# A change to a kernel

A Trainium2 kernel in raw Bass. Each change is traced through the code before it is run; then its result is given, and at the end why.

## The inputs

From the reference program:

~~~python
D_MODEL = 1024
BATCH = 1
SEQ = 512
DEPTH = 2
DEC_BATCH = 8
DEC_SEQ = 1
PAST_LEN = 2048
PAGE_SIZE = 128
N_BRANCH = 4
BRANCH_WIDTH = D_MODEL // 2
SC_CONV_W = 3
CF_CONV_W = 31
N_HEADS = 8
N_KV_HEADS = 2
HEAD_DIM = 64
GROUP = N_HEADS // N_KV_HEADS
WINDOW = 128
ATTN_BLOCK = 128
ROPE_THETA = 10000.0
GLA_HEADS = 4
GLA_DK = 64
GLA_DV = BRANCH_WIDTH // GLA_HEADS
GLA_GATE_RANK = 16
GLA_GATE_NORM = 16.0
GLA_CHUNK = 64
D_FF = -(-8 * D_MODEL // (3 * 256)) * 256
NEG_INF = -1e30
RMS_EPS = 1e-6
LN_EPS = 1e-5
IN_SPLITS = (BRANCH_WIDTH, BRANCH_WIDTH, BRANCH_WIDTH,
             BRANCH_WIDTH, BRANCH_WIDTH,
             N_HEADS * HEAD_DIM, N_KV_HEADS * HEAD_DIM, N_KV_HEADS * HEAD_DIM,
             GLA_HEADS * GLA_DK, GLA_HEADS * GLA_DK, GLA_HEADS * GLA_DV,
             GLA_HEADS * GLA_DV, GLA_GATE_RANK,
             N_BRANCH * D_MODEL)
IN_WIDTH = sum(IN_SPLITS)
IN_SPLIT_POINTS = tuple(int(s) for s in np.cumsum(IN_SPLITS)[:-1])
~~~

The reference program's inputs, by name, type and shape:

~~~text
x_prompt: float32 [1, 512, 1024]
x_sample: float32 [8, 1, 1024]
cache_swa_k: float32 [2, 8, 128, 2, 64]
cache_swa_v: float32 [2, 8, 128, 2, 64]
state_sconv: float32 [2, 8, 2, 512]
state_cconv: float32 [2, 8, 30, 512]
state_gla: float32 [2, 8, 4, 64, 128]
norm_mix: float32 [2, 1024]
w_in: float32 [2, 1024, 8976]
conv_short: float32 [2, 3, 512]
conv_conf: float32 [2, 31, 512]
conv_conf_b: float32 [2, 512]
conf_ln_g: float32 [2, 512]
conf_ln_b: float32 [2, 512]
q_norm: float32 [2, 64]
k_norm: float32 [2, 64]
attn_sinks: float32 [2, 8]
w_gla_gate: float32 [2, 16, 256]
b_gla_gate: float32 [2, 256]
gla_norm: float32 [2, 128]
w_branch: float32 [2, 4, 512, 1024]
w_out: float32 [2, 1024, 1024]
norm_ffn: float32 [2, 1024]
w_ffn_in: float32 [2, 1024, 5632]
w_ffn_out: float32 [2, 2816, 1024]
~~~

## The kernel

This version passes the check below. Parts that the changes do not touch are left out, as marked.

~~~python
from contextlib import ExitStack
import numpy as np
import concourse.bass as bass
from concourse import mybir
F32 = mybir.dt.float32
F32R = mybir.dt.float32r
BF16 = mybir.dt.bfloat16
U32 = mybir.dt.uint32
ALU = mybir.AluOpType
ACT = mybir.ActivationFunctionType
AX = mybir.AxisListType.X
P = 128
D_MODEL = 1024
SEQ = 512
DEPTH = 2
NS = 8
T = SEQ + NS
TH = T // 2
BW = 512
KD = D_MODEL // P
KB = BW // P
HEAD = 64
GROUP = 4
NKV = 2
WIN = 128
CHUNK = 64
NCHUNK = SEQ // CHUNK
NBLK = SEQ // P
D_FF = 2816
FC = D_FF // P
FA = 12
FB = FC - FA
W1, W2 = 3, 31
RMS_EPS, LN_EPS = 1e-6, 1e-5
NEG = -1e30
C_SCH, C_SCB, C_SCC, C_CFA, C_CFB = 0, 512, 1024, 1536, 2048
C_AQ, C_AK, C_AV, C_GQ, C_GK, C_GV, C_GG, C_GA, C_GATE = 2560, 3072, 3200, 3328, 3584, 3840, 4352, 4864, 4880
SLOTS = []
def _add(kind, *chunks):
    for c in chunks:
        SLOTS.append((kind, c))
# ... lines 42 to 51 left out
def _gate_steps(r):
    for half in range(2):
        _add(("gate", r), *range(4 * half, 4 * half + 4))
        _add(("branch", r), *range(4 * half, 4 * half + 4))
# ... lines 56 to 64 left out
NSLOT = len(SLOTS)
FIRST = {}
for _n, _k in enumerate(SLOTS):
    FIRST.setdefault(_k[0], _n)
S_AQ, S_AV, S_SCH, S_GATE_A, S_GQ, S_GA, S_GATE_C, S_GATE_B, S_GATE_D = (
    FIRST[k] for k in ("aq", "av", "sch", ("gate", 0), "gq", "ga", ("gate", 2), ("gate", 1), ("gate", 3)))
TILE_OF = []
# ... lines 72 to 82 left out
TILES_MIX = _t
TILE_LEN = [1024] * TILES_MIX
for _t in TILE_OF[S_GA][0]:
    TILE_LEN[_t] = 512
LAST_USE = {t: n for n, (ts, _) in enumerate(TILE_OF) for t in ts}
TILE_LEN += [1024] * 2
UNITS_MIX = TILES_MIX // 2
UNITS_O = KD // 2
UNITS = UNITS_MIX + UNITS_O + FA + KD + FB + KD
N_O = NSLOT
# ... lines 93 to 96 left out
T_O = TILES_MIX
T_F1A = T_O + KD
T_F2A = T_F1A + 2 * FA
T_F1B = T_F2A + 2 * KD
T_F2B = T_F1B + 2 * FB
ATT0 = S_AV + 7
ATT = [ATT0 + 3 * n for n in range(NBLK * NKV)]
SATT = S_AV + 4
G_VT, G_Z, G_KDT, G_U = S_GA + 1, S_GA + 3, S_GA + 8, S_GA + 10
LN0 = S_GA + 14
G_A = [S_GA + 18 + 2 * b for b in range(NBLK)]
G_S = [S_GA + 27, S_GA + 31]
G_N = S_GA + 33
TAPS = [(c, w) for p in (0, 2) for w in range(W2) for c in (p, p + 1)]
TAPS_AT = {}
_left = len(TAPS)
for _n, _m in [(n, 4) for n in range(4, 7)] + [(n, 4) for n in range(8, 17)] + [(n, 1) for n in range(17, 42)] \
        + [(n, 3) for n in range(42, 55)] + [(n, 2) for n in range(55, LN0)]:
    TAPS_AT[_n] = min(_m, _left)
    _left -= TAPS_AT[_n]
assert _left == 0, _left
PAR = {}
_at = 0
for _name, _w in (("gmix", KD), ("gffn", KD), ("cs", KB * W1), ("cc", KB * W2), ("ccb", KB), ("lng", KB), ("lnb", KB),
# ... lines 121 to 123 left out
NPAR = _at
CST = {}
# ... lines 126 to 130 left out
NCST = _at
def constants():
# ... lines 133 to 137 left out
    ang = np.tile(ang.T, (4, 1))
    q = np.arange(P)
    def put(name, v):
        a, b = CST[name]
        c[:v.shape[0], a:b] = v
# ... lines 143 to 159 left out
    tt = np.arange(T)
    scanm = np.tile(((tt % CHUNK != 0) & (tt < SEQ)).astype(np.float32), (P, 1))
    return c, glam, scanm
def build(nc, wt, xt, par, cst, glam_d, scan_d, kc, vc, scst, ccst, gst,
          yt, o_sc, o_scs, o_cc, o_ccs, o_k, o_ks, o_v, o_vs, o_g, o_gs, xres):
    ctx = ExitStack()
    with ctx:
        at = [2048]
        def place(name, shape, dt=F32, offset=None):
            size = int(np.prod(shape[1:])) * mybir.dt.size(dt)
            off = at[0] if offset is None else offset
            if offset is None:
                at[0] += (size + 31) // 32 * 32
            return nc.alloc_sbuf_tensor_at(name, list(shape), dt, offset=off)
        SL = T * 4
        raw = place("raw", [P, 2, 2048])
        whi = place("whi", [P, 4, 1024], F32R)
        wlo = place("wlo", [P, 4, 1024], F32R)
# ... lines 178 to 185 left out
        tmp = place("tmp", [P, 3, T])
        ssum = place("ssum", [P, T])
        base = at[0]
        x = place("x", [P, KD, T])
        prob = place("prob", [P, GROUP, 2 * P], offset=base)
        probt = place("probt", [P, 2, GROUP * P], offset=base + 2 * SL)
        sprob = place("sprob", [NS, NS, P], offset=base + 4 * SL)
        vs = place("vs", [P, NS, P], offset=base + 6 * SL)
        gv = place("gv", [P, 4, T], offset=base)
        vtok = place("vtok", [P, NBLK, 4 * P], offset=base + 4 * SL)
        cfu = place("cfu", [P, KB, W2 - 1 + SEQ])
        cacc = place("cacc", [P, KB, T])
        cfs = place("cfs", [P, KB, NS, W2])
        base = at[0]
        at[0] += 12 * SL
        q = place("q", [P, GROUP, T], offset=base)
        kt = place("kt", [P, T], offset=base + 4 * SL)
        vt = place("vt", [P, T], offset=base + 5 * SL)
        vb = place("vb", [P, NBLK, P], offset=base + 6 * SL)
        kts = place("kts", [P, NS, P], offset=base + 7 * SL)
        sh = place("sh", [P, NCHUNK, 2, P], offset=base)
        gq = place("gq", [P, 2, T], offset=base + 4 * SL)
        s0 = place("s0", [P, NS, P], offset=base + 6 * SL)
        gg = place("gg", [P, 4, T], offset=base + 8 * SL)
        mlo = place("mlo", [P, KD, T], F32R, offset=base)
        base = at[0]
        at[0] += 24 * SL
        ohi = [place(f"ohi{i}", [P, KB, T], F32R, offset=base + 8 * i * SL) for i in range(2)]
        olo = [place(f"olo{i}", [P, KB, T], F32R, offset=base + (8 * i + 4) * SL) for i in range(2)]
# ... lines 215 to 221 left out
        mhi = place("mhi", [P, KD, T], F32R, offset=base + 8 * SL)
# ... lines 223 to 229 left out
        def sm(a, b, rows=P):
            return small[0:rows, a:b]
# ... lines 232 to 235 left out
        gdecs = [sm(68 + 8 * p, 76 + 8 * p) for p in range(2)]
# ... lines 237 to 241 left out
        def cst_(name, rows=P):
            a, b = CST[name]
            return cs[0:rows, a:b]
        def par_(name, i=0, n=1, rows=P):
            a = PAR[name][0] + i
            return pr[0:rows, a:a + n]
        cosm, sinm, ident, ones = cst_("cos"), cst_("sin"), cst_("ident"), cst_("ones")
        acc = ctx.enter_context(nc.psum_tensor("acc", [P, 2, 2, 512], F32))
        m4 = ctx.enter_context(nc.psum_tensor("m4", [P, 4, 512], F32))
        def acc_of(slot):
            return acc[:, slot, :, 0:TH]
        def halves(ap):
            return ap.rearrange("p (a n) -> p a n", a=2)
        def m_halves(b):
            return m4[:, b:b + 2, 0:TH]
        def column(t, j):
            if isinstance(j, int):
                return t[:, j]
            return t[:, bass.ds(j, 1)].rearrange("p a n -> p (a n)")
        sems = []
        def sem(name):
            s = ctx.enter_context(nc.semaphore(name))
            sems.append(s)
            return s
        raw_in = [sem("raw_in0"), sem("raw_in1")]
        names = """hi_done lo_done acc_done acc_out
            cst_in par_in x_in x_out kts_in vs_in conv_in s0_in vnew_in kv_out sc_out cf_out s0_out outs
            xhi_done xlo_done ss_mm rstd_ln rstd_done ss_done
            e_done o_hi o_split m_hi m_split
            qk_sq qk_ss qk_ln qk_rn qk_n qk_rot qk_out
            v_t v_copied s_q s_scores s_sub s_exp s_p s_t s_tc s_pv s_out
            a_s a_max a_exp a_p a_t a_tc a_o a_out
            gv_t gv_c g_z g_abs g_log g_scan g_e1 g_e2 g_gap g_e3 g_prep g_kdt g_kdc g_u g_state
# ... lines 275 to 280 left out
            def __init__(self, eng, order):
                self.eng, self.order, self.count = eng, order, {}
            def __call__(self, ins, name=None):
                name = name or self.order
                self.count[name] = self.count.get(name, 0) + 1
                ins.then_inc(s[name], 1)
                self.last = name, self.count[name]
                return self.last
            def settled(self):
                self.need(self.last)
            def need(self, *points):
                for name, value in points:
                    self.eng.wait_ge(s[name], value)
        with nc.Block() as block:
            @block.sync
            def _(sp):
                sp.dma_start(x[:], xt).then_inc(s["x_in"], 16)
                sp.dma_start(cs[:], cst).then_inc(s["cst_in"], 16)
                sp.dma_start(glam[:], glam_d).then_inc(s["cst_in"], 16)
                sp.dma_start(scanm[:], scan_d).then_inc(s["cst_in"], 16)
                sp.wait_ge(s["cst_in"], 48)
            @block.vector
            def _(dve):
                v = Steps(dve, "vec_order")
                v(nc.vector.memset(small[:], 0.0))
                dve.wait_ge(s["x_in"], 16)
                at_ = v(nc.vector.tensor_tensor(ssum[:], x[:, 0], x[:, 0], ALU.mult))
                for k in range(1, KD):
                    if k >= 2:
                        v.need(at_)
                    sq = v(nc.vector.tensor_tensor(tmp[:, k % 2], x[:, k], x[:, k], ALU.mult))
                    v.need(sq)
                    at_ = v(nc.vector.tensor_tensor(ssum[:], ssum[:], tmp[:, k % 2], ALU.add))
                v.need(at_)
        nc.all_engine_barrier(sems_to_clear=range(first_sem.num, last_sem.num + 1))
        with nc.Fori(0, DEPTH) as layer:
            with nc.Block() as block:
                @block.sync
                def _(sp):
                    def unit(u, e, width):
                        if not (isinstance(u, int) and u < 2):
                            sp.wait_ge(s["lo_done"], u * 2 - 2)
                        sp.dma_start(raw[:, e, 0:width], wt[bass.ds(layer * UNITS + u, 1), :, 0:width]
                                     .rearrange("a p n -> (a p) n")).then_inc(raw_in[e], 16)
                    def units(first, last, width):
                        with sp.Fori(0, (last - first) // 2) as i:
                            for e in range(2):
                                unit(i * 2 + (first + e), e, width)
# ... lines 329 to 335 left out
                def _(pe):
                    def product(out, a_hi, a_lo, b_hi, b_lo, first, last):
                        for n, (a, b) in enumerate(((a_lo, b_hi), (a_hi, b_lo), (a_hi, b_hi))):
                            for h in range(2):
                                ins = nc.tensor.matmul(out[:, h], a, b[:, h * TH:h * TH + TH],
                                                       start=first and n == 0, stop=last and n == 2)
                        return ins
                    def tile_ready(t):
                        pe.wait_ge(s["lo_done"], t + 1)
                    def sum_over_channels(bank, operands, name, k_ready=None):
                        n = len(operands)
                        for k, o in enumerate(operands):
                            for h in range(2):
                                ins = nc.tensor.matmul(m4[:, bank + h, 0:TH], ones, o[:, h * TH:h * TH + TH],
                                                       start=k == 0, stop=k == n - 1)
                        ins.then_inc(s[name], 1)
                    def side(n):
# ... lines 353 to 509 left out
                                        ins = nc.tensor.matmul(m4[:, hh, p * P:p * P + P], gk[r, p, b * P:b * P + P],
                                                               gq[r, p, b * P:b * P + P], start=True, stop=True)
                                ins.then_inc(s["ga_a"], 1)
                        for p in range(2):
                            if n == G_S[p]:
                                pe.wait_ge(s["gs_v"], p + 1)
                                pe.wait_ge(s["s0_in"], 16 * (p + 1))
                                if p == 0:
                                    pe.wait_ge(s["ga_out"], NBLK)
                                else:
                                    pe.wait_ge(s["gs_s"], 1)
                                for hh in range(2):
                                    h = 2 * p + hh
# ... lines 523 to 526 left out
                                                         start=True, stop=True)
                                for hh in range(2):
                                    r = slice(hh * HEAD, hh * HEAD + HEAD)
                                    nc.tensor.matmul(m4[:, 2 + hh, 0:NS], ones[r], sa[r, p * NS:p * NS + NS],
                                                     start=True, stop=True)
                                    for b in range(NS):
                                        ins = nc.tensor.matmul(m4[:, 2 + hh, NS + b:NS + b + 1], s0[r, b],
                                                               gq[r, p, SEQ + b:SEQ + b + 1], start=True, stop=True)
                                ins.then_inc(s["gs_mm"], 1)
                        h = n - G_N
                        if 0 <= h < 4:
                            pe.wait_ge(s["gn_sq"], h + 1)
                            if h == 0:
# ... lines 540 to 545 left out
                    for n, (kind, c) in enumerate(SLOTS):
# ... lines 547 to 550 left out
                        if isinstance(kind, tuple) and kind[0] == "branch":
                            i, buf = order[kind[1]], kind[1] in (1, 2)
                            for k in range(KB):
                                if c == 0:
                                    pe.wait_ge(s["o_split"], 4 * i + k + 1)
                                w = slice(off + k * P, off + k * P + P)
                                ins = product(acc_of(n % 2), whi[:, tiles[0] % 4, w], wlo[:, tiles[0] % 4, w],
                                              ohi[buf][:, k], olo[buf][:, k], k == 0, k == KB - 1)
                        else:
                            per = KD // len(tiles)
                            for k in range(KD):
# ... lines 562 to 565 left out
                                ins = product(acc_of(n % 2), whi[:, t, w], wlo[:, t, w], xhi[:, k], xlo[:, k],
                                              k == 0, k == KD - 1)
                        ins.then_inc(s["acc_done"], 1)
                        side(n)
                    def whole(n, t, e, bh, bl, ready=None, first=0):
                        pe.wait_ge(s["acc_out"], n - 1)
                        tile_ready(t)
                        ts = (e + first) % 4
                        for k in range(KD):
                            if ready is not None:
                                pe.wait_ge(s[ready], k + 1 + (KD if ready == "xlo_done" else 0))
                            w = slice(k * P, k * P + P)
                            ins = product(acc_of(e % 2), whi[:, ts, w], wlo[:, ts, w], bh[:, k], bl[:, k],
                                          k == 0, k == KD - 1)
                        ins.then_inc(s["acc_done"], 1)
                    pe.wait_ge(s["acc_out"], N_O)
                    for e in range(4):
                        whole(N_O + e, T_O + e, e, mhi, mlo, "m_split" if e == 0 else None, T_O)
                    with pe.Fori(1, KD // 4) as i:
                        for e in range(4):
                            whole(i * 4 + (N_O + e), i * 4 + (T_O + e), e, mhi, mlo, None, T_O)
                    def ffn_in(n0, t0, count, first_half):
                        whole(n0, t0, 0, xhi, xlo, "xlo_done" if first_half else None, t0)
                        if first_half:
                            pe.wait_ge(s["ss_done"], KD)
                            sum_over_channels(0, [ssum], "ss_mm")
                        for e in range(1, 4):
                            whole(n0 + e, t0 + e, e, xhi, xlo, None, t0)
                        with pe.Fori(1, count // 2) as i:
                            for e in range(4):
                                whole(i * 4 + (n0 + e), i * 4 + (t0 + e), e, xhi, xlo, None, t0)
                    def ffn_out(n0, t0, count, before):
                        half = count // 2
                        def chunk(n, t, e, ready):
                            pe.wait_ge(s["acc_out"], n - 1)
                            tile_ready(t + 1)
                            for k in range(count):
                                if ready:
                                    pe.wait_ge(s["h_lo"], before + k + 1)
                                ts = (2 * e + k // half + t0) % 4
                                w = slice((k % half) * P, (k % half) * P + P)
                                ins = product(acc_of(e), whi[:, ts, w], wlo[:, ts, w], hhi[:, k], hlo[:, k],
                                              k == 0, k == count - 1)
                            ins.then_inc(s["acc_done"], 1)
                        for e in range(2):
                            chunk(n0 + e, t0 + 2 * e, e, e == 0)
# ... lines 612 to 619 left out
                def _(a):
                    st = Steps(a, "act_order")
                    def act(out, in_, func=ACT.Copy, name=None, **kw):
                        return st(nc.scalar.activation(out, in_, func, **kw), name)
                    def load(out, in_, name):
                        a.dma_start(out, in_).then_inc(s[name], 16)
                    def of(d):
                        n = len(d.shape)
                        v = d[bass.ds(layer, 1)]
                        names = " ".join("abcdef"[:n - 1])
                        return v.rearrange(f"z {names} -> (z a) {' '.join('bcdef'[:n - 2])}")
                    def hi(e, ts, length, count=None, free=None, off=0):
                        if count is not None:
                            a.wait_ge(raw_in[e], count)
                        if free is not None:
                            a.wait_ge(s["acc_done"], free)
                        nc.scalar.activation(whi[:, ts, 0:length], raw[:, e, off:off + length], ACT.Copy)\
                            .then_inc(s["hi_done"], 1)
                    def mix_hi(t):
                        hi((t // 2) % 2, t % 4, TILE_LEN[t], 16 * (t // 4 + 1) if t % 2 == 0 else None,
                           LAST_USE[t - 4] + 1 if t >= 4 else None, (t % 2) * 1024)
                    def rsqrt(out, in_, scale, eps, first, last):
                        st.need(act(out, in_, ACT.Ln, first, scale=scale, bias=eps))
                        act(out.rearrange("p a n -> p (a n)"), out.rearrange("p a n -> p (a n)"), ACT.Exp, last,
                            scale=-0.5)
                    def sigmoid(out, in_, name):
                        st.need(act(out, in_, ACT.Exp, scale=-1.0))
                        st.need(act(out, out, ACT.Ln, bias=1.0))
                        act(out, out, ACT.Exp, name, scale=-1.0)
# ... lines 649 to 660 left out
                    def side(n):
# ... lines 662 to 679 left out
                        if n == SATT:
                            a.wait_ge(s["v_t"], 1)
                            act(vb[:].rearrange("p b n -> p (b n)"), m4[:, 0], name="act_order")
                            st.need(act(vnew, m4[0:NS, 1, 0:P], name="v_copied"))
                            a.wait_ge(s["vs_in"], 16)
                            for b in range(NS):
                                load(vs[WIN - 1:WIN, b], vnew[b:b + 1], "vnew_in")
                        if n == SATT + 1:
# ... lines 688 to 691 left out
                            a.wait_ge(s["s_q"], 1)
                            a.wait_ge(s["vnew_in"], 16 * NS)
                            load(of(o_k), kt[:, SEQ - WIN:SEQ], "kv_out")
                            load(of(o_v), vt[:, SEQ - WIN:SEQ], "kv_out")
# ... lines 696 to 715 left out
                        c = n - (ATT[-1] + 5)
                        if 0 <= c < KB:
                            if c == 0:
                                st.need(("a_out", 8))
                                a.wait_ge(s["s_out"], 2)
                                a.wait_ge(s["kv_out"], 64)
                                load(s0[:], gst_of(0), "s0_in")
                            act(ohi[1][:, c], q[:, c], name="o_hi")
                        if n == G_VT + 1:
                            a.wait_ge(s["gv_t"], 1)
                            for b in range(NBLK):
                                act(vtok[:, b], m4[:, b], name="gv_c" if b == NBLK - 1 else None)
                        for p in range(2):
# ... lines 729 to 748 left out
                        if n == LN0 + 1:
                            a.wait_ge(s["ln_xc"], 1)
                            a.wait_ge(s["cf_out"], 32)
                            for c in range(KB):
                                act(cfu[:, c, 0:T], cacc[:, c], ACT.Square, "ln_sq" if c == KB - 1 else None)
                        if n == LN0 + 3:
                            a.wait_ge(s["ln_var"], 1)
                            rsqrt(halves(tmp[:, 0]), m_halves(0), 1.0 / BW, LN_EPS, None, "ln_r")
                        if n == LN0 + 4:
                            for c in range(KB):
                                a.wait_ge(s["ln_y"], c + 1)
                                sigmoid(cfu[:, c, 0:T], cacc[:, c], "ln_e")
                        for b in range(NBLK):
                            if n == G_A[b] + 2:
                                a.wait_ge(s["ga_o"], b + 1)
                                for hh in range(2):
                                    act(gv[:, hh:4:2, b * P:b * P + P],
                                        m4[:, 2 + hh, 0:256].rearrange("p (h n) -> p h n", h=2),
                                        name="ga_out" if hh else None)
                        if n == S_GATE_B:
                            a.wait_ge(s["acc_done"], S_GATE_B)
                            for c in range(KB):
                                a.wait_ge(s["ln_o"], c + 1)
                                act(ohi[1][:, c], cacc[:, c], name="o_hi")
                        if n == G_S[0] + 2:
                            a.wait_ge(s["gs_s"], 1)
                            load(gs_out_of(0), s0[:], "s0_out")
                            a.wait_ge(s["s0_out"], 16)
                            load(s0[:], gst_of(1), "s0_in")
                        if n == G_S[1] + 2:
                            a.wait_ge(s["gs_s"], 2)
                            load(gs_out_of(1), s0[:], "s0_out")
                        h = n - (G_N + 1)
                        if 0 <= h < 4:
                            a.wait_ge(s["gn_mm"], h + 1)
                            if h:
                                a.wait_ge(s["gn_o"], h)
                            else:
# ... lines 787 to 797 left out
                        if 0 <= h < 4:
                            a.wait_ge(s["gn_o"], h + 1)
                            act(ohi[0][:, h], gv[:, h], name="o_hi")
                            if h == 3:
                                a.wait_ge(s["o_split"], 16)
                                load(x[:], xres, "x_in")
                    def o_g_of():
                        return o_g[bass.ds(layer, 1)].rearrange("z p c n -> (z p) c n")
                    def gst_of(p):
                        return gst[bass.ds(layer, 1), p].rearrange("z p b n -> (z p) b n")
                    def gs_out_of(p):
                        return o_gs[bass.ds(layer, 1), p].rearrange("z p b n -> (z p) b n")
                    def gla_tmp(p):
                        return (tmp[:, 2], ge[:]) if p == 0 else (tmp[:, 0], tmp[:, 1])
# ... lines 812 to 837 left out
                    def ahead(i, e, c0, rate, length, u0, ts0, off=1024):
                        count = (i + (u0 // 2 + 1 + e)) * 16
                        for j in range(2):
                            hi((e + 1) % 2, (ts0 + 2 * e + 2 + j) % 4, length, count if j == 0 else None,
                               (i * (2 * rate) + (c0 + rate * e)) if j == 0 else None, j * off)
# ... lines 843 to 875 left out
                    def ffn_out(n0, t0, count, last):
                        length = count // 2 * P
                        with a.Fori(0, KD // 2 - 1) as i:
                            for e in range(2):
                                ahead(i, e, n0, 1, length, t0 // 2, t0, length)
                        ahead(KD // 2 - 1, 0, n0, 1, length, t0 // 2, t0, length)
                        if not last:
                            ahead(KD // 2 - 1, 1, n0, 1, 1024, t0 // 2, t0)
# ... lines 884 to 891 left out
                def _(dve):
                    st = Steps(dve, "vec_order")
                    def tt(out, in0, in1, op, name=None):
                        return st(nc.vector.tensor_tensor(out, in0, in1, op), name)
                    def stt(out, in0, scalar, in1, op0, op1, name=None):
                        return st(nc.vector.scalar_tensor_tensor(out=out, in0=in0, scalar=scalar, in1=in1, op0=op0,
                                                                 op1=op1), name)
                    def lo(e, ts, length, t, off=0):
                        dve.wait_ge(s["hi_done"], t + 1)
                        nc.vector.tensor_tensor(wlo[:, ts, 0:length], raw[:, e, off:off + length],
                                                whi[:, ts, 0:length].bitcast(F32), ALU.subtract)\
                            .then_inc(s["lo_done"], 1)
                    def mix_lo(t):
                        lo((t // 2) % 2, t % 4, TILE_LEN[t], t, (t % 2) * 1024)
                    def x_lo(k, gain, count):
                        dve.wait_ge(s["xhi_done"], count)
                        stt(xlo[:, k], x[:, k], par_(gain, k), xhi[:, k].bitcast(F32), ALU.mult, ALU.subtract,
                            "xlo_done")
                    def split(out, in_, hi_, name, ready):
                        dve.wait_ge(s[ready[0]], ready[1])
                        tt(out, in_, hi_.bitcast(F32), ALU.subtract, name)
                    def out_of(n, dst, name="acc_out"):
                        dve.wait_ge(s["acc_done"], n + 1)
                        return tt(halves(dst), acc_of(n % 2), halves(rstd[:]), ALU.mult, "acc_out")
# ... lines 916 to 931 left out
                    def gla_tmp(p):
                        return (tmp[:, 2], ge[:]) if p == 0 else (tmp[:, 0], tmp[:, 1])
                    def side(n):
# ... lines 935 to 1054 left out
                        if n == LN0:
                            dve.wait_ge(s["conv_in"], 32)
                            for c in range(KB):
                                w = par_("cc", c * W2, W2).unsqueeze(1).broadcast_to([P, NS, W2])
# ... lines 1059 to 1062 left out
                                                           ALU.add), "conv_done" if c == KB - 1 else None)
                        if n == LN0 + 1:
                            dve.wait_ge(s["ln_sum"], 1)
                            for c in range(KB):
                                stt(halves(cacc[:, c]), m_halves(0), -1.0 / BW, halves(cacc[:, c]), ALU.mult, ALU.add,
                                    "ln_xc" if c == KB - 1 else None)
                        if n == LN0 + 3:
                            dve.wait_ge(s["ln_r"], 1)
                            rs = [stt(cacc[:, c], cacc[:, c], par_("lng", c), tmp[:, 0], ALU.mult, ALU.mult)
                                  for c in range(KB)]
                            for c in range(KB):
                                st.need(rs[c])
                                st(nc.vector.tensor_scalar(cacc[:, c], cacc[:, c], par_("lnb", c), None, ALU.add),
                                   "ln_y")
                        if n == LN0 + 5:
                            for c in range(KB):
                                dve.wait_ge(s["ln_e"], c + 1)
                                tt(cacc[:, c], cacc[:, c], cfu[:, c, 0:T], ALU.mult, "ln_o")
                        for b in range(NBLK):
                            if n == G_A[b] + 1:
                                dve.wait_ge(s["ga_a"], b + 1)
                                if b:
                                    dve.wait_ge(s["ga_o"], b)
                                for hh in range(2):
                                    for p in range(2):
                                        st(nc.vector.copy_predicated(am[:, 2 * hh + p], glam[:],
                                                                     m4[:, hh, p * P:p * P + P]),
                                           "ga_m" if hh and p else None)
                        if n == S_GATE_B:
                            for c in range(KB):
                                split(olo[1][:, c], cacc[:, c], ohi[1][:, c], "o_split", ("o_hi", 8 + c + 1))
                        for p in range(2):
                            if n == G_S[p]:
                                if p == 0:
                                    dve.wait_ge(s["ga_o"], NBLK)
                                    for pp in range(2):
                                        r = tt(sa[:, pp * NS:pp * NS + NS], gq[:, pp, SEQ:T], gk[:, pp, SEQ:T],
# ... lines 1100 to 1108 left out
                            if n == G_S[p] + 1:
                                dve.wait_ge(s["gs_mm"], p + 1)
                                for hh in range(2):
                                    h = 2 * p + hh
                                    st.need(tt(t8, m4[:, 2 + hh, 0:NS], gv[:, h, SEQ:T], ALU.mult))
                                    st.need(tt(gv[:, h, SEQ:T], t8, m4[:, 2 + hh, NS:2 * NS], ALU.add))
                                for b in range(NS):
                                    stt(s0[:, b], s0[:, b], gdecs[p][:, b:b + 1],
                                        m4[:, b // 4, (b % 4) * P:(b % 4) * P + P], ALU.mult, ALU.add,
                                        "gs_s" if b == NS - 1 else None)
                        h = n - (G_N + 1)
                        if 0 <= h < 4:
                            dve.wait_ge(s["gn_r"], h + 1)
                            st.need(stt(gv[:, h], gv[:, h], par_("gn"), ge[:], ALU.mult, ALU.mult))
# ... lines 1123 to 1125 left out
                    def evac(n, kind, c):
# ... lines 1127 to 1132 left out
                        elif kind == "cfa":
                            r = out_of(n, gt[:, 2 + c % 2])
                            st.need(r)
                            dve.wait_ge(s["e_done"], exp_at["cfb", c])
                            dve.wait_ge(s["conv_in"], 32)
                            u = tt(cfs[:, c, :, W2 - 1], gt[:, 2 + c % 2, SEQ:T], gt[:, c % 2, SEQ:T], ALU.mult)
                            written[("cfu", c)] = tt(cfu[:, c, W2 - 1:W2 - 1 + SEQ], gt[:, 2 + c % 2, 0:SEQ],
# ... lines 1140 to 1151 left out
                            st.need(out_of(n, tmp[:, c % 2]))
                            tt(scs[:, c, :, W1 - 1], tmp[:, c % 2, SEQ:T], sct[:, c % 2, SEQ:T], ALU.mult)
                            tt(scu[:, c, W1 - 1:W1 - 1 + SEQ], tmp[:, c % 2, 0:SEQ], sct[:, c % 2, 0:SEQ], ALU.mult,
                               "sc_written")
                        elif kind == "scb":
                            y = sct[:, 2]
                            st.need(("sc_written", c + 1))
                            if c:
                                dve.wait_ge(s["o_hi"], c)
                            w = [par_("cs", c * W1 + i) for i in range(W1)]
                            for i in range(W1):
                                up, us = scu[:, c, i:i + SEQ], scs[:, c, :, i]
                                if i == 0:
                                    r1 = st(nc.vector.tensor_scalar(y[:, 0:SEQ], up, w[0], None, ALU.mult))
                                    r2 = st(nc.vector.tensor_scalar(y[:, SEQ:T], us, w[0], None, ALU.mult))
                                else:
                                    st.need(r1, r2)
                                    r1 = stt(y[:, 0:SEQ], up, w[i], y[:, 0:SEQ], ALU.mult, ALU.add)
                                    r2 = stt(y[:, SEQ:T], us, w[i], y[:, SEQ:T], ALU.mult, ALU.add)
                            st.need(out_of(n, tmp[:, c % 2]), r1, r2)
                            tt(y, y, tmp[:, c % 2], ALU.mult, "sc_o")
                            split(olo[0][:, c], y, ohi[0][:, c], "o_split", ("o_hi", c + 1))
                        elif kind == "gq":
                            if c == 0:
                                dve.wait_ge(s["kv_out"], 64)
                            out_of(n, gq[:, c])
                        elif kind == "gk":
# ... lines 1179 to 1189 left out
                        elif branch:
                            i = c % 4
                            dve.wait_ge(s["acc_done"], n + 1)
                            dve.wait_ge(s["e_done"], exp_at[("gate", kind[1]), c])
                            if kind[1] == 0:
                                if c == 0:
                                    dve.wait_ge(s["sc_out"], 32)
                                tt(halves(mg[:, c]), acc_of(n % 2), halves(gt[:, i]), ALU.mult, "acc_out")
                            else:
                                r = tt(halves(gt[:, i]), acc_of(n % 2), halves(gt[:, i]), ALU.mult, "acc_out")
                                if kind[1] == 3:
# ... lines 1201 to 1204 left out
                                    if c == 0:
                                        dve.wait_ge(s["s0_out"], 32)
                                        dve.wait_ge(s["sh_out"], 16)
                                    split(mlo[:, c], mg[:, c], mhi[:, c], "m_split", ("m_hi", c + 1))
# ... lines 1209 to 1230 left out
                    def ahead(i, e, length, t0, j, off=1024):
                        lo((e + 1) % 2, (t0 + 2 * e + 2 + j) % 4, length, i * 4 + (t0 + 2 * e + 2 + j), j * off)
# ... lines 1233 to 1273 left out
                        def chunk(i, e, length, off):
                            if length:
                                for j in range(2):
                                    ahead(i, e, length, t0, j, off)
                            dve.wait_ge(s["acc_done"], i * 2 + (n0 + e + 1))
                            xj = column(x, i * 2 + e)
                            nc.vector.tensor_tensor(halves(xj), halves(xj), acc_of(e), ALU.add)\
                                .then_inc(s["acc_out"], 1)
# ... lines 1282 to 1297 left out
                    def square_add(g, xj, e, done):
                        nc.gpsimd.tensor_tensor(tmp[:, e], xj, xj, ALU.mult).then_inc(s["ss_sq"], 1)
                        g.wait_ge(s["ss_sq"], done + 1)
                        g.wait_ge(s["ss_done"], done)
                        nc.gpsimd.tensor_tensor(ssum[:], ssum[:], tmp[:, e], ALU.add).then_inc(s["ss_done"], 1)
# ... lines 1303 to 1323 left out
            def _(sp):
                sp.dma_start(yt, x[:]).then_inc(s["outs"], 16)
                sp.wait_ge(s["outs"], 16)
def lay_out(inputs):
# ... lines 1328 to 1336 left out
    def tile(w, cols, k0, k1):
        return w[k0 * P:k1 * P][:, cols].reshape(k1 - k0, P, P).transpose(1, 0, 2).reshape(P, -1)
# ... lines 1339 to 1368 left out
    def put(name, v, rows=P):
        a, b = PAR[name]
        par[:, 0:rows, a:b] = v
    def cols(v, n):
        return v.reshape(DEPTH, n, P).transpose(0, 2, 1)
# ... lines 1374 to 1380 left out
    put("qn", np.tile(f["q_norm"], (1, NKV))[:, :, None])
    put("kn", np.tile(f["k_norm"], (1, NKV))[:, :, None])
# ... lines 1383 to 1398 left out
_OUTS = [("yt", (P, KD, T)), ("o_sc", (DEPTH, P, KB, W1 - 1)), ("o_scs", (DEPTH, P, KB, NS, W1 - 1)),
# ... lines 1400 to 1402 left out
def kernel(**inputs):
# ... lines 1404 to 1407 left out
    ins = [nc.dram_tensor("in_" + k, list(v.shape), mybir.dt.from_np(v.dtype), kind="ExternalInput").ap()
           for k, v in arrays.items()]
    outs = [nc.dram_tensor(k, list(shape), F32, kind="ExternalOutput").ap() for k, shape in _OUTS]
    xres = nc.dram_tensor("xres", [P, KD, T], F32, kind="Internal").ap()
# ... lines 1412 to 1415 left out
    def channels(v, *axes):
        v = np.moveaxis(np.moveaxis(v, 2, -1), 1, -1)
        return v.reshape(*v.shape[:-2], BW)
    kh = got["o_k"].reshape(DEPTH, 1, NKV, HEAD, WIN).transpose(0, 1, 4, 2, 3)
    vh = got["o_v"].reshape(DEPTH, 1, NKV, HEAD, WIN).transpose(0, 1, 4, 2, 3)
    ks = got["o_ks"].reshape(DEPTH, NKV, HEAD, NS, WIN).transpose(0, 3, 4, 1, 2)
# ... lines 1422 to 1429 left out
~~~

## The check

Each version is built for the chip and then run in the instruction-level simulator with its race detector on. The run must end, and the outputs must be finite and agree with the reference within bounds. A version can fail by a data race, a semaphore race, a deadlock, NaN or inf, wrong values, a read of memory that it has not written, or a refusal by the build. The simulator fills memory that was never written with NaN and refuses most reads of bytes that still belong to an earlier tile.

## Change 1, to the kernel above

~~~diff
--- before.py
+++ after.py
@@ -102,16 +102,16 @@
 ATT0 = S_AV + 7
 ATT = [ATT0 + 3 * n for n in range(NBLK * NKV)]
 SATT = S_AV + 4
-G_VT, G_Z, G_KDT, G_U = S_GA + 1, S_GA + 3, S_GA + 8, S_GA + 10
+G_VT, G_Z, G_KDT, G_U = S_GA + 1, S_GA + 3, S_GA + 9, S_GA + 12
 LN0 = S_GA + 14
 G_A = [S_GA + 18 + 2 * b for b in range(NBLK)]
-G_S = [S_GA + 27, S_GA + 31]
-G_N = S_GA + 33
+G_S = [S_GA + 27, S_GA + 30]
+G_N = S_GA + 32
 TAPS = [(c, w) for p in (0, 2) for w in range(W2) for c in (p, p + 1)]
 TAPS_AT = {}
 _left = len(TAPS)
-for _n, _m in [(n, 4) for n in range(4, 7)] + [(n, 4) for n in range(8, 17)] + [(n, 1) for n in range(17, 42)] \
-        + [(n, 3) for n in range(42, 55)] + [(n, 2) for n in range(55, LN0)]:
+for _n, _m in [(n, 3) for n in range(4, 17)] + [(n, 1 if isinstance(SLOTS[n][0], tuple) and SLOTS[n][0][0] == "branch"
+                                                else 2) for n in range(17, 42)] + [(n, 3) for n in range(42, LN0 - 2)]:
     TAPS_AT[_n] = min(_m, _left)
     _left -= TAPS_AT[_n]
 assert _left == 0, _left
@@ -193,6 +193,7 @@
         vs = place("vs", [P, NS, P], offset=base + 6 * SL)
         gv = place("gv", [P, 4, T], offset=base)
         vtok = place("vtok", [P, NBLK, 4 * P], offset=base + 4 * SL)
+        cfu_at = at[0]
         cfu = place("cfu", [P, KB, W2 - 1 + SEQ])
         cacc = place("cacc", [P, KB, T])
         cfs = place("cfs", [P, KB, NS, W2])
@@ -205,7 +206,7 @@
         kts = place("kts", [P, NS, P], offset=base + 7 * SL)
         sh = place("sh", [P, NCHUNK, 2, P], offset=base)
         gq = place("gq", [P, 2, T], offset=base + 4 * SL)
-        s0 = place("s0", [P, NS, P], offset=base + 6 * SL)
+        s0 = [place("s0", [P, NS, P], offset=base + 6 * SL), place("s1", [P, NS, P], offset=cfu_at)]
         gg = place("gg", [P, 4, T], offset=base + 8 * SL)
         mlo = place("mlo", [P, KD, T], F32R, offset=base)
         base = at[0]
@@ -265,7 +266,7 @@
             return s
         raw_in = [sem("raw_in0"), sem("raw_in1")]
         names = """hi_done lo_done acc_done acc_out
-            cst_in par_in x_in x_out kts_in vs_in conv_in s0_in vnew_in kv_out sc_out cf_out s0_out outs
+            cst_in par_in x_in x_out kts_in vs_in conv_in s0_in s1_in vnew_in kv_out sc_out cf_out s0_out outs
             xhi_done xlo_done ss_mm rstd_ln rstd_done ss_done
             e_done o_hi o_split m_hi m_split
             qk_sq qk_ss qk_ln qk_rn qk_n qk_rot qk_out
@@ -513,7 +514,7 @@
                         for p in range(2):
                             if n == G_S[p]:
                                 pe.wait_ge(s["gs_v"], p + 1)
-                                pe.wait_ge(s["s0_in"], 16 * (p + 1))
+                                pe.wait_ge(s[f"s{p}_in"], 16)
                                 if p == 0:
                                     pe.wait_ge(s["ga_out"], NBLK)
                                 else:
@@ -530,7 +531,7 @@
                                     nc.tensor.matmul(m4[:, 2 + hh, 0:NS], ones[r], sa[r, p * NS:p * NS + NS],
                                                      start=True, stop=True)
                                     for b in range(NS):
-                                        ins = nc.tensor.matmul(m4[:, 2 + hh, NS + b:NS + b + 1], s0[r, b],
+                                        ins = nc.tensor.matmul(m4[:, 2 + hh, NS + b:NS + b + 1], s0[p][r, b],
                                                                gq[r, p, SEQ + b:SEQ + b + 1], start=True, stop=True)
                                 ins.then_inc(s["gs_mm"], 1)
                         h = n - G_N
@@ -579,8 +580,19 @@
                                           k == 0, k == KD - 1)
                         ins.then_inc(s["acc_done"], 1)
                     pe.wait_ge(s["acc_out"], N_O)
-                    for e in range(4):
-                        whole(N_O + e, T_O + e, e, mhi, mlo, "m_split" if e == 0 else None, T_O)
+                    for e in range(2):
+                        tile_ready(T_O + e)
+                    for ks in (range(KD - 1), range(KD - 1, KD)):
+                        for e in range(2):
+                            for k in ks:
+                                pe.wait_ge(s["m_split"], k + 1)
+                                w = slice(k * P, k * P + P)
+                                ins = product(acc_of(e), whi[:, (T_O + e) % 4, w], wlo[:, (T_O + e) % 4, w],
+                                              mhi[:, k], mlo[:, k], k == 0, k == KD - 1)
+                            if ks[-1] == KD - 1:
+                                ins.then_inc(s["acc_done"], 1)
+                    for e in range(2, 4):
+                        whole(N_O + e, T_O + e, e, mhi, mlo, None, T_O)
                     with pe.Fori(1, KD // 4) as i:
                         for e in range(4):
                             whole(i * 4 + (N_O + e), i * 4 + (T_O + e), e, mhi, mlo, None, T_O)
@@ -719,7 +731,7 @@
                                 st.need(("a_out", 8))
                                 a.wait_ge(s["s_out"], 2)
                                 a.wait_ge(s["kv_out"], 64)
-                                load(s0[:], gst_of(0), "s0_in")
+                                load(s0[0][:], gst_of(0), "s0_in")
                             act(ohi[1][:, c], q[:, c], name="o_hi")
                         if n == G_VT + 1:
                             a.wait_ge(s["gv_t"], 1)
@@ -754,10 +766,10 @@
                         if n == LN0 + 3:
                             a.wait_ge(s["ln_var"], 1)
                             rsqrt(halves(tmp[:, 0]), m_halves(0), 1.0 / BW, LN_EPS, None, "ln_r")
-                        if n == LN0 + 4:
-                            for c in range(KB):
-                                a.wait_ge(s["ln_y"], c + 1)
-                                sigmoid(cfu[:, c, 0:T], cacc[:, c], "ln_e")
+                        c = n - (LN0 + 4)
+                        if 0 <= c < KB:
+                            a.wait_ge(s["ln_y"], c + 1)
+                            sigmoid(cfu[:, c, 0:T], cacc[:, c], "ln_e")
                         for b in range(NBLK):
                             if n == G_A[b] + 2:
                                 a.wait_ge(s["ga_o"], b + 1)
@@ -765,19 +777,20 @@
                                     act(gv[:, hh:4:2, b * P:b * P + P],
                                         m4[:, 2 + hh, 0:256].rearrange("p (h n) -> p h n", h=2),
                                         name="ga_out" if hh else None)
-                        if n == S_GATE_B:
-                            a.wait_ge(s["acc_done"], S_GATE_B)
-                            for c in range(KB):
-                                a.wait_ge(s["ln_o"], c + 1)
-                                act(ohi[1][:, c], cacc[:, c], name="o_hi")
+                        c = n - S_GATE_B
+                        if 0 <= c < KB:
+                            if c == 0:
+                                a.wait_ge(s["acc_done"], S_GATE_B)
+                            a.wait_ge(s["ln_o"], c + 1)
+                            act(ohi[1][:, c], cacc[:, c], name="o_hi")
+                            if c == KB - 1:
+                                load(s0[1][:], gst_of(1), "s1_in")
                         if n == G_S[0] + 2:
                             a.wait_ge(s["gs_s"], 1)
-                            load(gs_out_of(0), s0[:], "s0_out")
-                            a.wait_ge(s["s0_out"], 16)
-                            load(s0[:], gst_of(1), "s0_in")
+                            load(gs_out_of(0), s0[0][:], "s0_out")
                         if n == G_S[1] + 2:
                             a.wait_ge(s["gs_s"], 2)
-                            load(gs_out_of(1), s0[:], "s0_out")
+                            load(gs_out_of(1), s0[1][:], "s0_out")
                         h = n - (G_N + 1)
                         if 0 <= h < 4:
                             a.wait_ge(s["gn_mm"], h + 1)
@@ -1066,18 +1079,15 @@
                             for c in range(KB):
                                 stt(halves(cacc[:, c]), m_halves(0), -1.0 / BW, halves(cacc[:, c]), ALU.mult, ALU.add,
                                     "ln_xc" if c == KB - 1 else None)
-                        if n == LN0 + 3:
+                        c = n - (LN0 + 3)
+                        if 0 <= c < KB:
                             dve.wait_ge(s["ln_r"], 1)
-                            rs = [stt(cacc[:, c], cacc[:, c], par_("lng", c), tmp[:, 0], ALU.mult, ALU.mult)
-                                  for c in range(KB)]
-                            for c in range(KB):
-                                st.need(rs[c])
-                                st(nc.vector.tensor_scalar(cacc[:, c], cacc[:, c], par_("lnb", c), None, ALU.add),
-                                   "ln_y")
-                        if n == LN0 + 5:
-                            for c in range(KB):
-                                dve.wait_ge(s["ln_e"], c + 1)
-                                tt(cacc[:, c], cacc[:, c], cfu[:, c, 0:T], ALU.mult, "ln_o")
+                            st.need(stt(cacc[:, c], cacc[:, c], par_("lng", c), tmp[:, 0], ALU.mult, ALU.mult))
+                            st(nc.vector.tensor_scalar(cacc[:, c], cacc[:, c], par_("lnb", c), None, ALU.add), "ln_y")
+                        c = n - (LN0 + 5)
+                        if 0 <= c < KB:
+                            dve.wait_ge(s["ln_e"], c + 1)
+                            tt(cacc[:, c], cacc[:, c], cfu[:, c, 0:T], ALU.mult, "ln_o")
                         for b in range(NBLK):
                             if n == G_A[b] + 1:
                                 dve.wait_ge(s["ga_a"], b + 1)
@@ -1088,9 +1098,9 @@
                                         st(nc.vector.copy_predicated(am[:, 2 * hh + p], glam[:],
                                                                      m4[:, hh, p * P:p * P + P]),
                                            "ga_m" if hh and p else None)
-                        if n == S_GATE_B:
-                            for c in range(KB):
-                                split(olo[1][:, c], cacc[:, c], ohi[1][:, c], "o_split", ("o_hi", 8 + c + 1))
+                        c = n - S_GATE_B
+                        if 0 <= c < KB:
+                            split(olo[1][:, c], cacc[:, c], ohi[1][:, c], "o_split", ("o_hi", 8 + c + 1))
                         for p in range(2):
                             if n == G_S[p]:
                                 if p == 0:
@@ -1113,7 +1123,7 @@
                                     st.need(tt(t8, m4[:, 2 + hh, 0:NS], gv[:, h, SEQ:T], ALU.mult))
                                     st.need(tt(gv[:, h, SEQ:T], t8, m4[:, 2 + hh, NS:2 * NS], ALU.add))
                                 for b in range(NS):
-                                    stt(s0[:, b], s0[:, b], gdecs[p][:, b:b + 1],
+                                    stt(s0[p][:, b], s0[p][:, b], gdecs[p][:, b:b + 1],
                                         m4[:, b // 4, (b % 4) * P:(b % 4) * P + P], ALU.mult, ALU.add,
                                         "gs_s" if b == NS - 1 else None)
                         h = n - (G_N + 1)
@@ -1155,6 +1165,7 @@
                                "sc_written")
                         elif kind == "scb":
                             y = sct[:, 2]
+                            gate_b = out_of(n, tmp[:, c % 2])
                             st.need(("sc_written", c + 1))
                             if c:
                                 dve.wait_ge(s["o_hi"], c)
@@ -1168,7 +1179,7 @@
                                     st.need(r1, r2)
                                     r1 = stt(y[:, 0:SEQ], up, w[i], y[:, 0:SEQ], ALU.mult, ALU.add)
                                     r2 = stt(y[:, SEQ:T], us, w[i], y[:, SEQ:T], ALU.mult, ALU.add)
-                            st.need(out_of(n, tmp[:, c % 2]), r1, r2)
+                            st.need(gate_b, r1, r2)
                             tt(y, y, tmp[:, c % 2], ALU.mult, "sc_o")
                             split(olo[0][:, c], y, ohi[0][:, c], "o_split", ("o_hi", c + 1))
                         elif kind == "gq":
~~~

### Trace

1. Hunks in order.
 - Schedule: `G_KDT`, `G_U`, `G_S[1]`, `G_N` and `TAPS_AT` move.
 - Placement: `s0` becomes a list; the second tensor lies at `cfu_at`.
 - Semaphores: `s1_in` is added. PE waits `s{p}_in` at 16 and reads `s0[p]`.
 - PE output projection: the first two chunks interleave over `acc_of(0)` and `acc_of(1)`, waiting `m_split` and `lo_done`.
 - ACT: the sigmoid and `ohi[1]` copies spread over four slots; the `s0[1]` load follows the last copy; the `s0_out` wait goes.
 - DVE: the gain/bias step, `ln_o` and `olo[1]` spread over four slots; the state update uses `s0[p]`; in `scb`, `out_of` into `tmp[:, c % 2]` moves up.

2. Slots. The widths give 39 plain slots plus 64 gate/branch slots, 103 in all. The slot order is partly left out. The ranges 17..41 and 42..54 and the tuple order fit `S_GA` = 50, `LN0` = 64, `S_GATE_C` = 55, `S_GATE_B` = 71, `S_GATE_D` = 87. These are inferred numbers, used to check order only.

3. Taps. There are 4*31 = 124. Slots 4..16 give 39. Slots 17..41 give 1 or 2 each, at least 25, and 42 with eight branch slots. Slots 42..61 offer 60, and 43 are left, so the assertion holds at about slot 56. Could a tap for channels 2 and 3 precede its `cfu` write? These begin at tap 62, which slot 25 (39 + 18 = 57) has not reached, long after the front slots. The line that issues taps is left out; an extra group at slot 7 still belongs to channels 0 and 1.

4. Does `s0[1]` overwrite live `cfu`? It holds 8*128*4 = 4096 bytes; `cfu` holds 4*542*4 = 8672, so channel 0 and most of channel 1 are hit. The load is issued on ACT after `a.wait_ge(s["ln_o"], c + 1)` with c = 3, so value 4. Each `ln_o` increment is carried by the DVE multiply that reads `cfu[:, c, 0:T]`, the last reader. The sigmoid writes precede it through `ln_e`. The squares were consumed before `ln_var`, and the `cfu` output DMAs were waited by ACT as `cf_out` 32. The fourth `ln_o` closes it.

5. Who reads the new tensor before it is filled? PE at `G_S[1]` waits `s1_in` at 16, the full increment of its only printed DMA. The Trainium skill's DMA engine page says that full count means all data landed. The DVE update follows `gs_mm`, which follows that wait. The new name lies inside the `names` list, so the lookup exists; the clearing at the layer end is partly left out, but the setup barrier clears a first-to-last range.

6. What covered the removed `s0_out` wait of 16? It protected reloading the single buffer, which no longer occurs. The two stores now add 32 together, and DVE waits `s0_out` 32 before `mlo` covers `s0[0]`. Value 32 cannot be met by a part of the two. That wait also ends the read of the `cfu` bytes before the layer ends. Where the `cfu` pad is zeroed is left out, though the old sigmoid already overwrote columns 0..519 of every channel.

7. Do the spread LN steps deadlock? DVE issues `ln_y` at 67..70, ACT the sigmoid at 68..71, DVE `ln_o` at 69..72, ACT `o_hi` at 71..74 and DVE `olo` at 71..74. First: ACT slot 71 needs `ln_y` 4 from slot 70, then `ln_o` 1 from slot 69. Middle: slot 73 needs `ln_o` 3 from slot 71. Last: slot 74 needs `ln_o` 4 from slot 72, which needs `ln_e` 4 from ACT slot 71. Each reach is backward. PE's first branch of gate B, slot 75, needs `o_split` 12, finished at slot 74. The count of `o_hi` still runs 9..12.

8. Is `tmp[:, 0]` kept until slot 70? It is written by ACT at 67 and now read at 67..70. `gla_tmp(1)` also names it, for preparation ahead of the transposes at `G_KDT` = 59; `ge` and the gn steps come at 82 or later. Printed gate evacuations use `gt` and `mg`. Lines between are left out; no printed writer falls in the window.

9. Output projection. `pe.wait_ge(s["acc_out"], N_O)` frees both slots. Each slot and half is its own PSUM bank, so two open groups never share a zero region; `start` occurs at k = 0 only and the k = 7 pass stops each. Tiles `T_O` and `T_O + 1` belong to the mix stage: `TILE_LEN += [1024] * 2` gives them lengths, and their slots are freed by `LAST_USE[t - 4] + 1`, a mix count. So the two `tile_ready` waits do not depend on the output chunks. `m_split` reaches 8 in order c, and the evacuation posts `acc_out` before it, with no cycle. `acc_done` is posted for e = 0 then e = 1; `whole(N_O + 2)` needs `acc_out` N_O + 1 as formerly.

10. `scb`. Does the early write of `tmp[:, c % 2]` race with the `scc` multiplies that read it? The old write came after `st.need(("sc_written", c + 1))`; the new one comes before. Both are DVE instructions in program order. The Trainium skill's VectorE page calls the queue strict FIFO and warns about read after write; here the reader is earlier and the later instruction writes. Whether the detector demands a semaphore for this direction is not shown. If the four `scc` slots precede all `scb` slots, intervening waits cover it anyway. The later RAW is closed by `st.need(gate_b, r1, r2)`. The `o_hi` wait that follows guards `y`, not `tmp`.

11. GLA times. `G_N - G_S[1]` stays 2. PE at `G_S[1]` still waits `gs_s` 1, so `m4` has been read by DVE. `G_U` moves to 62, ahead of `LN0`; its waits and second half are left out.

12. Weighing. The riskiest new access is the DMA into `cfu`, closed by the fourth `ln_o`. Next are the `scb` write-after-read on one engine and the hidden `tmp[:, 0]` and `G_U` neighbours. No printed line shows a failure, so the forecast is a pass.

Verdict before the run: it passes the check (chance of passing: 76 in 100).

### Result

The version passed the check.

## Why change 1 passed

A near version failed with a semaphore race:

~~~text
SemaphoreRace: PE (I-4188) waits for semaphore $113 s0_in >= 16, which can be met by Activation (I-7485) (incremented it to 16) and also by Activation (I-7729) (incremented it to 32): on hardware the wait may pass after either.
~~~

From that version to this one:

~~~diff
--- before.py
+++ after.py
@@ -267,5 +267,5 @@
         raw_in = [sem("raw_in0"), sem("raw_in1")]
         names = """hi_done lo_done acc_done acc_out
-            cst_in par_in x_in x_out kts_in vs_in conv_in s0_in vnew_in kv_out sc_out cf_out s0_out outs
+            cst_in par_in x_in x_out kts_in vs_in conv_in s0_in s1_in vnew_in kv_out sc_out cf_out s0_out outs
             xhi_done xlo_done ss_mm rstd_ln rstd_done ss_done
             e_done o_hi o_split m_hi m_split
@@ -515,5 +515,5 @@
                             if n == G_S[p]:
                                 pe.wait_ge(s["gs_v"], p + 1)
-                                pe.wait_ge(s["s0_in"], 16 * (p + 1))
+                                pe.wait_ge(s[f"s{p}_in"], 16)
                                 if p == 0:
                                     pe.wait_ge(s["ga_out"], NBLK)
@@ -785,5 +785,5 @@
                             act(ohi[1][:, c], cacc[:, c], name="o_hi")
                             if c == KB - 1:
-                                load(s0[1][:], gst_of(1), "s0_in")
+                                load(s0[1][:], gst_of(1), "s1_in")
                         if n == G_S[0] + 2:
                             a.wait_ge(s["gs_s"], 1)
~~~

The easiest break is the second state load. It now goes to its own buffer and is issued with the last `ohi[1]` copy, `if c == KB - 1:`, so it no longer waits for `gs_s` 1. In the kernel before, one semaphore was safe: ACT issued that load only after `a.wait_ge(s["gs_s"], 1)` and the `s0_out` wait. `gs_s` 1 follows `gs_mm`, which PE raises only after passing its first `s0_in` wait.

With that chain gone, both loads can be issued before PE reaches its wait for p = 0. The near version kept the old expression `16 * (p + 1)`, which is 16 for p = 0, and both loads raised `s0_in`. The message says just this: PE (I-4188) waits for 16, which I-7485 (to 16) or I-7729 (to 32) can meet; they are likely the two state loads.

The rule comes from the message. The Trainium skill's DMA page agrees: when two DMAs in flight share a semaphore, the later one's early increments can fill the count, so each slot needs its own.

`pe.wait_ge(s[f"s{p}_in"], 16)` with the load on `"s1_in"` gives each wait one producer. The fourth `ln_o` wait keeps the load off `cfu` until its last printed reader is done. No chip run is shown.

The trace in hindsight. The forecast was right. Step 5 decided it: `s1_in` has one printed DMA and is waited at its full 16. It did not say that a shared `s0_in` would race once the load moved ahead of PE's first wait. Step 4 soundly closed the overlap with `cfu`.

Step 10 says "The Trainium skill's VectorE page calls the queue strict FIFO"; that wording stands on the TensorE and PSUM pages.

Steps 2, 3, 7, 8 and 11 rest on inferred slot numbers. Step 8 also places `ge` at 82 or later, though the printed `gla_tmp(0)` names `ge` too; that does not touch `tmp[:, 0]`. Step 9 guesses that tiles `T_O` and `T_O + 1` are prepared in the mix stage; those lines are left out. The pass settles, for the simulator only, the early `scb` write, `tmp[:, 0]` and the moved `G_U`.

To carry over. When a load is moved ahead of the consumer's wait for an earlier load on the same semaphore, check whether both can now be in flight, and if so that each load has its own semaphore and its own full-count wait, or that every wait on the shared semaphore counts both loads.
